# A change to a kernel

A Trainium2 kernel in raw Bass. Each change is traced through the code before it is run; then its result is given, and at the end why.

## The inputs

From the reference program:

~~~python
D_MODEL = 1024
BATCH = 1
SEQ = 1024
DEPTH = 1
DEC_BATCH = 8
DEC_SEQ = 1
PAST_LEN = 4096
PAGE_SIZE = 128
D_MIX = D_MODEL
NSA_WIDTH = D_MIX // 2
SSM_WIDTH = D_MIX - NSA_WIDTH
HEAD_DIM = 64
N_HEADS = NSA_WIDTH // HEAD_DIM
N_KV = 2
GQA = N_HEADS // N_KV
KV_WIDTH = N_KV * HEAD_DIM
N_BRANCH = 3
CMP_BLOCK = 32
SEL_BLOCK = 64
CMP_PER_SEL = SEL_BLOCK // CMP_BLOCK
N_SEL = 16
WINDOW = 512
WIN_QBLOCK = 128
SEL_QCHUNK = 32
SSM_GROUP = 16
N_SSM_GROUPS = SSM_WIDTH // SSM_GROUP
SSM_STATE = 64
N_BUCKETS = 32
MAX_DISTANCE = 128
N_MEM = 256
MEM_HEADS = 4
MEM_HEAD_DIM = 128
MEM_WIDTH = MEM_HEADS * MEM_HEAD_DIM
D_FF = -(-(8 * D_MODEL) // (3 * 256)) * 256
EPS = 1e-6
NEG = -1e30
TINY = 1e-30
FORCE = 1e4
SCALE = HEAD_DIM ** -0.5
MEM_SCALE = MEM_HEAD_DIM ** -0.5
OFF_KVC = NSA_WIDTH
OFF_KVS = OFF_KVC + 2 * KV_WIDTH
OFF_KVW = OFF_KVS + 2 * KV_WIDTH
OFF_GATE = OFF_KVW + 2 * KV_WIDTH
OFF_U = OFF_GATE + N_HEADS * N_BRANCH
IN_COLS = OFF_U + SSM_WIDTH
~~~

The reference program's inputs, by name, type and shape:

~~~text
x_prompt: float32 [1, 1024, 1024]
x_sample: float32 [8, 1, 1024]
cache_kv_cmp: float32 [1, 320, 128, 2, 2, 64]
cache_kv_sel: float32 [1, 320, 128, 2, 2, 64]
cache_kv_win: float32 [1, 8, 512, 2, 2, 64]
state_ssm_re: float32 [1, 8, 32, 64]
state_ssm_im: float32 [1, 8, 32, 64]
cache_mem_kv: float32 [1, 8, 256, 2, 4, 128]
page_table: int32 [8, 32]
mem_prompt: float32 [1, 256, 1024]
w_in: float32 [1, 1024, 1816]
w_out: float32 [1, 1024, 1024]
norm_g: float32 [1, 6, 1024]
grp_norm_g: float32 [1, 1024]
cmp_pos: float32 [1, 2, 32, 64]
cmp_proj: float32 [1, 2, 64, 64]
rel_bias: float32 [32, 8]
ssm_a_re: float32 [1, 32, 64]
ssm_a_im: float32 [1, 32, 64]
ssm_b_re: float32 [1, 32, 64, 16]
ssm_b_im: float32 [1, 32, 64, 16]
ssm_c_re: float32 [1, 32, 16, 64]
ssm_c_im: float32 [1, 32, 16, 64]
ssm_d: float32 [1, 512]
ssm_log_dt: float32 [1, 32]
glu_w: float32 [1, 512, 512]
glu_b: float32 [1, 512]
mem_norm_g: float32 [1, 1024]
xq: float32 [1, 1024, 512]
xkv: float32 [1, 1024, 1024]
xo: float32 [1, 512, 1024]
ffn_wi: float32 [1, 1024, 5632]
ffn_wo: float32 [1, 2816, 1024]
~~~

## The kernel

This version passes the check below. Parts that the changes do not touch are left out, as marked.

~~~python
from contextlib import ExitStack
from math import log, pi
import numpy as np
import concourse.bass as bass
from concourse import mybir
F32 = mybir.dt.float32
F32R = mybir.dt.float32r
I32 = mybir.dt.int32
U32 = mybir.dt.uint32
ALU = mybir.AluOpType
ACT = mybir.ActivationFunctionType
X = mybir.AxisListType.X
P = 128
D = 1024
KD = D // P
T = 1024
NT = T // P
DB = 8
TC = T + DB
# ... lines 20 to 49 left out
XH = 4
NM = 256
EPS = 1e-6
TINY = 1e-30
SC = HD ** -0.5
NEG = -1e30 / SC
FLOOR = -1e20 / SC
XSC = P ** -0.5
# ... lines 58 to 91 left out
TAIL = [("glu", 0), ("gT", 0), ("gT", 1), ("gT", 2)] + [("n0", i) for i in range(4)]
TAIL += [("glu", 1), ("gT", 3)] + [("n0", i) for i in range(4, NT)]
TAIL += [("wT", b) for b in range(DB)] + [("gT", 4), "wS", ("gT", 5), ("glu", 2), "wP", ("gT", 6), "wO", ("gT", 7), ("glu", 3)]
TAIL += [("gT", n) for n in range(8, 2 * DB)]
KV_AT = {4: 1, 8: 2, 13: 3, 18: 5, 22: 6, 26: 7}
# ... lines 97 to 102 stand in the diff
        if i <= NT:
            order.append((f"b{n}", i))
        if i == 1:
            order.append(("rs", n))
        if i >= LAG:
            order.append((f"f{n}", i - LAG))
    return order
def psum_plan():
    order = ["par"] + [("n1", i) for i in range(NT + 1)] + ["C", "h0"]
    order += [("in", m, c) for m in range(4, 6) for c in range(2)]
    order += [("mn", i) for i in range(2)]
    order += [("in", m, c) for m in range(6, 8) for c in range(2)]
    order += [("mk", c) for c in range(8)]
    order += [("SA", 0)]
    for j in range(NPAIR):
        order += ([("SA", j + 1)] if j + 1 < NPAIR else []) + [("SB", j)]
# ... lines 119 to 124 left out
    order += ["ys", "st"] + [("sst", q) for q in range(4)]
    n = len(attention_units())
    for a in range(n + AHEAD + 1):
        if a < n:
            order.append(("SC", a))
        if AHEAD <= a < n + AHEAD:
            order.append(("TR", a - AHEAD))
        if a > AHEAD:
            order.append(("PV", a - AHEAD - 1))
        order += BETWEEN.get(a, [])
    for key in TAIL:
        order += [key + (0,), key + (1,)] if key[0] == "glu" else [key]
    order += ["gS"] + [("ss", c) for c in range(2)] + ["gP", "gO", "oT0", "oT1"]
    order += [("n0", NT)]
    order += [("wo", m, c) for m in range(8) for c in range(2)]
# ... lines 140 to 150 stand in the diff
        if item[0] == "o":
            order += [("wf", item[1], item[2] + n, c) for n in range(2) for c in range(2)]
        else:
            order += [item + (c,) for c in range(2)]
    order += [("b3", i) for i in range(NT + 1)]
    return {k: n for n, k in enumerate(order)}
def hymba_step(nc, x_prompt, x_sample, cache_kv_cmp, cache_kv_sel, cache_kv_win, state_ssm_re, state_ssm_im,
               cache_mem_kv, page_table, mem_prompt, w_in, w_out, norm_g, grp_norm_g, cmp_pos, cmp_proj,
               rel_bias, ssm_a_re, ssm_a_im, ssm_b_re, ssm_b_im, ssm_c_re, ssm_c_im, ssm_d, ssm_log_dt,
               glu_w, glu_b, mem_norm_g, xq, xkv, xo, ffn_wi, ffn_wo,
               y_prompt, y_sample, p_kv_cmp, p_kv_sel, p_kv_win, p_ssm_re, p_ssm_im, p_mem_kv,
               s_kv_cmp, s_kv_sel, s_kv_win, s_ssm_re, s_ssm_im):
    U = psum_plan()
    AT = attention_units()
    ctx = ExitStack()
    with ctx:
        def sb(name, shape, dt=F32):
            return ctx.enter_context(nc.sbuf_tensor(name, shape, dt))
        def sem(name):
            return ctx.enter_context(nc.semaphore(name))
# ... lines 171 to 182 left out
        st = sb("st", [P, 64])
# ... lines 184 to 202 left out
        A = sb("A", [P, 49504])
        def at(first, *shape):
            n = int(np.prod(shape))
            v = A[:, first:first + n]
            if len(shape) == 2:
                v = v.rearrange("p (a b) -> p a b", b=shape[1])
            elif len(shape) == 3:
                v = v.rearrange("p (a b c) -> p a b c", b=shape[1], c=shape[2])
            elif len(shape) == 4:
                v = v.rearrange("p (a b c d) -> p a b c d", b=shape[1], c=shape[2], d=shape[3])
            return v
# ... lines 214 to 231 left out
        NS = 4
# ... lines 233 to 273 left out
        BT = at(18464, NH, T)
# ... lines 275 to 309 left out
        yT = at(37152, KD, TC)
        q2T = at(26720, XH, TC)
        mkv = at(30848, 2, D)
        mkT = at(46432, XH, NM)
        grow = at(45408, D)
        tb = at(45408, 4, D)
        ysum = [None, at(18496, TC), at(45408, TC)]
# ... lines 317 to 330 stand in the diff
        hL = exact("hL", 9216, KD, TC)
        hRaw = exact("hRaw", 9216, KD, TC, dt=F32)
        gH = exact("gH", 26720, FG, TC)
        gL = exact("gL", 26720 + FG * TC, FG, TC)
        gRaw = exact("gRaw", 26720 + FG * TC, FG, TC, dt=F32)
        wRaw = exact("wRaw", 33056, NS, KD * P, dt=F32)
        mAH = exact("mAH", 44896, 4, TC)
        mSH = exact("mSH", 22624, 4, TC)
        mH = [mAH[:, k] for k in range(4)] + [mSH[:, k] for k in range(4)]
        mRaw = [None] + [exact(f"mS{k}", 10208 + k * TC, TC, dt=F32) for k in range(4)]
        mAL = exact("mAL", 14336, 4, TC)
        mL = [mAL[:, k] for k in range(4)] + [exact(f"mSL{k}", 10208 + k * TC, TC) for k in range(4)]
# ... lines 343 to 347 left out
        def slot(key):
            s = U[key] % 4
            return PS[:, 2 * s:2 * s + 2, :].rearrange("p a b -> p (a b)")
        def chunked(key):
            s = U[key] % 4
# ... lines 353 to 358 stand in the diff
        w_loaded = [sem(f"w_loaded{s}") for s in range(NS)]
        consts = sem("consts")
        params = sem("params")
        x_in = [sem(f"x_in{s}") for s in range(NT + 1)]
# ... lines 363 to 373 left out
        y_sum = sem("y_sum")
        mem_stat = sem("mem_stat")
        on_stat = sem("on_stat")
        oF_ready = sem("oF_ready")
# ... lines 378 to 384 stand in the diff
        rt_ready = sem("rt_ready")
        kv_stored = [sem(f"kv_stored{s}") for s in range(2)]
        kv_ready = sem("kv_ready")
        prod_ready = sem("prod_ready")
# ... lines 389 to 426 left out
        grow_in = sem("grow_in")
        res_stat = sem("res_stat")
        res_sum = sem("res_sum")
        res_norm = sem("res_norm")
# ... lines 431 to 438 stand in the diff
        m_lo = sem("m_lo")
        ms_hi = sem("ms_hi")
        ms_lo = sem("ms_lo")
        mt_hi = sem("mt_hi")
# ... lines 443 to 455 left out
        def full(eng, key):
            eng.wait_ge(filled, U[key] + 1)
        def read_out(eng, key):
            eng.wait_ge(emptied[U[key] % 4], U[key] // 4 + 1)
        def free(ins, key):
            ins.then_inc(emptied[U[key] % 4], 1)
        class Own:
            def __init__(self, eng, s):
                self.eng, self.sem, self.n = eng, s, 0
            def step(self, ins):
                ins.then_inc(self.sem, 1)
                self.n += 1
            def settle(self):
                self.eng.wait_ge(self.sem, self.n)
            def then(self, ins):
                self.step(ins)
                self.settle()
        stream = []
        wi_, wo_ = w_in[0], w_out[0]
        def weights_in(m):
            c0 = m * P if m < 4 else OFF_U + (m - 4) * P
            stream.append((wi_[:, c0:c0 + P], KD, ("in", m, 1)))
        for m in range(4, 8):
            weights_in(m)
        for m in range(8):
            stream.append((xkv[0][:, m * P:(m + 1) * P], KD, ("mk", m)))
        first_q = len(stream)
        for m in range(4):
            weights_in(m)
        first_glu = len(stream)
        for m in range(2):
            stream.append((glu_w[0][:, m * P:(m + 1) * P], 4, ("glu", m, 1)))
        for m in range(2, 4):
            stream.append((glu_w[0][:, m * P:(m + 1) * P], 4, ("glu", m, 1)))
        first_wo = len(stream)
        for m in range(8):
# ... lines 492 to 497 stand in the diff
        first_ffn = len(stream)
        for item in ffn:
            if item[0] == "o":
                tiles = group_tiles(item[1])
                src = ffn_wo[0][tiles[0] * P:(tiles[-1] + 1) * P, item[2] * P:(item[2] + 2) * P]
                stream.append((src, len(tiles), None))
            else:
                c0 = item[1] * P + (DFF if item[0] == "u" else 0)
                stream.append((ffn_wi[0][:, c0:c0 + P], KD, None))
# ... lines 507 to 517 left out
        def _(sp):
            for i in range(NT + 1):
                c0, n = token_tile(i)
                src = x_prompt[0, c0:c0 + n, :] if i < NT else x_sample[:, 0, :]
                sp.dma_start(xin[0:n, i, :], src).then_inc(x_in[i], 16)
            def state_parameters():
                with nc.allow_non_contiguous_dma(reason="rows of 16 numbers"):
                    for part, src in enumerate((ssm_b_re, ssm_b_im)):
                        sp.dma_start(braw[:, part], src[0].rearrange("(j a) p i -> (a p) j i", a=2)).then_inc(b_in, 16)
# ... lines 527 to 529 left out
                for part, src in enumerate((state_ssm_re, state_ssm_im)):
                    sp.dma_start(h0row[0:DB, part], src[0].rearrange("b g p -> b (g p)")).then_inc(c_in, 16)
            def past_parameters():
                with nc.allow_non_contiguous_dma(reason="page numbers, one for each compressed block"):
                    for b in range(DB):
                        sp.dma_start(ptc[:, b:b + 1], bass.AP(page_table.tensor, b * NPAGE, [[1, NPAGE], [0, 4], [1, 1]])).then_inc(pt_in, 16)
                sp.dma_start(ptrow[:, :], bass.AP(page_table.tensor, 0, [[NPAGE, DB], [0, NH], [1, NPAGE]])).then_inc(pt_in, 16)
                for n in range(4):
                    for c in range(2):
                        sp.dma_start(posP[32 * n:32 * n + 32, c * P:(c + 1) * P].rearrange("l (g d) -> l g d", g=2),
                                     bass.AP(cmp_pos.tensor, c * CB * HD, [[HD, CB], [0, NKV], [1, HD]])).then_inc(pos_in, 16)
                sp.wait_ge(pblk_zero, 1)
                for c in range(2):
                    for h in range(2):
                        sp.dma_start(pblk[64 * h:64 * h + 64, c, 64 * h:64 * h + 64], cmp_proj[0, c]).then_inc(pos_in, 16)
            for it, (src, kt, _) in enumerate(stream):
                if it == 2:
                    state_parameters()
                    full(sp, ("n1", 1))
                    sp.dma_start(mrow, mem_prompt[0].rearrange("(i p) d -> p i d", p=P)).then_inc(mem_in, 16)
                if it == NS:
                    past_parameters()
                if it == first_q:
# ... lines 553 to 558 stand in the diff
                    sp.wait_ge(rows_saved, 64)
                    for b in range(DB):
                        sp.dma_start(bass.AP(s_kv_win.tensor, b * WIN * 256, [[256, WIN - 1], [1, 256]]),
                                     bass.AP(cache_kv_win.tensor, (b * WIN + 1) * 256, [[256, WIN - 1], [1, 256]])).then_inc(win_stored, 16)
                    sp.dma_start(bass.AP(s_kv_win.tensor, (WIN - 1) * 256, [[WIN * 256, DB], [1, 256]]), win_row).then_inc(win_stored, 16)
                    full(sp, ("SC", len(AT) - 1))
                elif it >= NS and not first_glu < it < first_glu + NS:
                    full(sp, stream[it - NS][2])
                if it == first_glu + 2:
                    sp.wait_ge(win_stored, 16 * (DB + 1))
                    for b in range(DB):
                        rows = s_kv_win[0, b].rearrange("(p r) c g d -> p r c (g d)", r=4)
                        sp.dma_start(wK[:, b], rows[:, :, 0]).then_inc(nbuf_in, 16)
                        sp.dma_start(wV[:, b], rows[:, :, 1]).then_inc(nbuf_in, 16)
                cols_ = src.shape[1]
                ring_slot = wRaw[:, it % NS] if it in split_number else wring[:, it % NS].rearrange("p k n -> p (k n)")
                sp.dma_start(ring_slot[:, 0:kt * cols_]
                             .rearrange("p (k n) -> p k n", n=cols_),
                             src.rearrange("(k p) n -> p k n", p=P)).then_inc(w_loaded[it % NS], 16)
        @block.tensor
        def _(pe):
            item = [0]
            def open_(key):
                if U[key] >= 4:
                    pe.wait_ge(emptied[U[key] % 4], U[key] // 4)
                return slot(key)
            def mm(out, lhsT, rhs, start=True, stop=True):
                return nc.tensor.matmul(out, lhsT=lhsT, rhs=rhs, start=start, stop=stop, skip_group_check=True)
            def tr(out, in_):
                b, n = in_.base_partition(), in_.shape[0]
                return nc.tensor.transpose(out, in_, ident[b:b + n, b:b + n])
# ... lines 590 to 592 left out
            def next_weights():
                it = item[0]
                item[0] += 1
                pe.wait_ge(w_loaded[it % NS], 16 * (it // NS + 1))
# ... lines 597 to 624 left out
            tr(s[:, 128:128 + NPAIR], drow[0:NPAIR]).then_inc(filled, 1)
# ... lines 626 to 684 left out
            for j in range(NPAIR):
# ... lines 686 to 693 left out
                mm(s[:, 528:528 + NC], Tm[j % 2], U2[:, j]).then_inc(filled, 1)
# ... lines 695 to 707 left out
            mm(s[0:32, 32:32 + P], csum[:, 1], pblk[:, 1]).then_inc(filled, 1)
# ... lines 709 to 732 left out
            tr(s[0:32, 0:P], H[:, NC].rearrange("p a j -> p (a j)")).then_inc(filled, 1)
# ... lines 734 to 739 left out
            def compressed_branch(key):
# ... lines 741 to 749 left out
                elif key[0] == "sP":
# ... lines 751 to 754 left out
                    mm(s[:, P:2 * P], summ[:, b, P:2 * P], pblk[:, 1]).then_inc(filled, 1)
# ... lines 756 to 763 left out
                elif key == "sps":
                    pe.wait_ge(pc_ready, 1)
                    s = open_(key)
                    mm(s[0:64, 0:P], same[:, :], Pc[0:64]).then_inc(filled, 1)
                elif key == "scT":
                    s = open_(key)
                    tr(s[:, 0:64], Pc[0:64]).then_inc(filled, 1)
# ... lines 771 to 776 left out
                elif key == "ix1":
                    pe.wait_ge(phys_ready, 1)
                    s = open_(key)
                    tr(s[0:SLOTS, 0:64], phys[0:64, 0:SLOTS]).then_inc(filled, 1)
                elif key == "ix2":
                    read_out(pe, "ix1")
                    s = open_(key)
                    mm(s[0:SL, 0:64], spread[:, :], p15[0:SLOTS]).then_inc(filled, 1)
# ... lines 785 to 955 left out
            def residual(n):
# ... lines 957 to 959 left out
                for i in range(NT + 1 + LAG):
# ... lines 961 to 969 left out
                    if i >= LAG:
# ... lines 971 to 974 left out
                        for k in range(KD):
                            ins = tr(s[:, k * P:k * P + r], tb[0:r, t % 4, k * P:(k + 1) * P])
# ... lines 977 to 986 left out
            for h in range(XH):
                for i in range(2):
                    ins = tr(s[:, (2 * h + i) * P:(2 * h + i + 1) * P], mkv[:, i, h * P:(h + 1) * P])
            ins.then_inc(filled, 1)
# ... lines 991 to 1026 stand in the diff
                    for h in range(XH):
                        ins = mm(s[:, h * NM:(h + 1) * NM], q2T[:, h, i * P:(i + 1) * P], mkT[:, h])
# ... lines 1029 to 1035 stand in the diff
                    ins.then_inc(filled, 1)
                if i >= 3:
                    t = i - 3
                    read_out(pe, ("XT", t))
                    s = open_(("XO", t))
                    for h in range(XH):
                        for c in range(2):
# ... lines 1043 to 1049 stand in the diff
            residual(2)
            pe.wait_ge(h_lo, NT + 1)
            for it, tile in enumerate(ffn):
                pe.wait_ge(w_lo, NWO + it + 1)
                wh, wl = wH[it % 2], wL[it % 2]
# ... lines 1055 to 1083 left out
        def _(pool):
# ... lines 1085 to 1117 left out
            g.tensor_copy(dtrow[0:NPAIR].rearrange("j (a p) -> j a p", a=2),
                          dt2[:, :].unsqueeze(2).to_broadcast([NPAIR, 2, 64])).then_inc(consts, 1)
# ... lines 1120 to 1194 left out
            def gather(n):
                b, gg = n // 2, n % 2
                col = b * 8 + 4 * gg
                pool.indirect_dma_start(out=gring[n % 3][0:SL], out_offset=None, in_=pool_s,
                                        in_offset=bass.IndirectOffsetOnAxis(ap=line[:, col:col + 1], axis=0))\
# ... lines 1200 to 1206 left out
                full(pool, ("gT", n - 3))
                pool.wait_ge(vs_ready, n - 2)
                gather(n)
            full(pool, ("gT", 2 * DB - 1))
            pool.wait_ge(vs_ready, 2 * DB)
# ... lines 1212 to 1227 stand in the diff
                dst = y_prompt[0, i * P:(i + 1) * P] if i < NT else y_sample[:, 0]
                pool.dma_start(dst, x1[0:n, i]).then_inc(stored, 16)
            pool.wait_ge(stored, 16 * (NT + 1))
            pool.wait_ge(mkv_out, 16)
# ... lines 1232 to 1237 left out
        def _(act):
            own = Own(act, act_own)
            a_ = nc.scalar
            def f(out, in_, func=ACT.Copy, **kw):
                return a_.activation(out, in_, func, **kw)
# ... lines 1243 to 1251 left out
            act.dma_start(drow[0:NPAIR].rearrange("j (l c) -> j l c", l=L4),
                          bass.AP(ssm_d.tensor, 0, [[32, NPAIR], [0, L4], [1, 32]])).then_inc(params, 16)
            act.wait_ge(consts, 4)
            def mean_square(i):
# ... lines 1256 to 1258 left out
                f(st[0:n, 16 + i:17 + i], st[0:n, i:i + 1], ACT.Sqrt, scale=1.0 / D, bias=eps_c[0:n]).then_inc(rt_ready, 1)
# ... lines 1260 to 1262 left out
            f(prm[:, 0], cols[:, 104:120], ACT.Exp).then_inc(s5_fun, 1)
            act.wait_ge(s5_arg, 2)
            f(prm[:, 2], prm[:, 1], ACT.Exp).then_inc(s5_fun, 1)
# ... lines 1266 to 1268 left out
            for i in range(2):
                own.then(f(junk2, mrow[:, i], ACT.Square, accum_out=st[:, i:i + 1]))
                f(st[:, 16 + i:17 + i], st[:, i:i + 1], ACT.Sqrt, scale=1.0 / D, bias=eps_c[:, :]).then_inc(mem_stat, 1)
# ... lines 1272 to 1311 left out
            for i in range(NT + 1):
# ... lines 1313 to 1319 left out
                f(kvst[0:n, i % 2, 0:KVC], slot(("kv", i))[0:n, 0:KVC]).then_inc(kv_ready, 1)
# ... lines 1321 to 1346 left out
            act.sem_inc(states_staged, 1)
# ... lines 1348 to 1353 left out
            act.sem_inc(states_staged, 1)
            def softmax_rows(n, src_ready, stat, x, s, scale=SC):
                act.wait_ge(src_ready, n)
                f(x, x, ACT.Exp, bias=st[0:s, 33:34], scale=scale, accum_out=st[0:s, 34:35]).then_inc(stat, 1)
# ... lines 1358 to 1374 left out
            def weights_hi(n):
                item, it = split[n]
                act.wait_ge(w_loaded[it % NS], 16 * (it // NS + 1))
# ... lines 1378 to 1380 left out
                f(parts_at(n)[0][:, 0:size], wRaw[:, it % NS, 0:size]).then_inc(w_hi, 1)
# ... lines 1382 to 1393 left out
            for a in range(n_at + AHEAD + 1):
# ... lines 1395 to 1398 left out
                if a < n_at and br == 0:
                    act.wait_ge(c_raw, i + 1)
                    f(Pm[:, a % NPM, 0:NH * nk], Pm[:, a % NPM, 0:NH * nk], ACT.Exp, scale=SC).then_inc(exp_ready, 1)
                elif a < n_at:
                    r = a % 8 + (40 if br == 2 and i >= 4 else 0)
                    read_out(act, ("SC", a))
                    f(Pm[:, a % NPM, 0:nk], Pm[:, a % NPM, 0:nk], ACT.Exp, bias=st[:, r:r + 1], scale=-1.0,
                      accum_out=st[:, 16 + a % 8:17 + a % 8]).then_inc(exp_ready, 1)
# ... lines 1407 to 1416 left out
            def glu_out(m):
                for c in range(2):
                    key = ("glu", m, c)
                    full(act, key)
                    if c == 0:
                        ins = f(oF[:, m, 0:2 * CH].rearrange("p (a n) -> p a n", a=2), chunked(key), ACT.Sigmoid,
                                bias=cols[:, 64 + m:65 + m])
# ... lines 1424 to 1426 left out
            def output_square(i):
# ... lines 1428 to 1430 left out
                f(st[0:n, c + 1:c + 2], st[0:n, c:c + 1], ACT.Sqrt, scale=1.0 / 512, bias=eps_c[0:n]).then_inc(on_stat, 1)
# ... lines 1432 to 1459 left out
            for c in range(2):
                key = ("ss", c)
                full(act, key)
                if c == 0:
                    ins = f(RS[:, 0:2 * CH].rearrange("p (a n) -> p a n", a=2), chunked(key), ACT.Sqrt,
                            scale=1.0 / 512, bias=eps_c[:, :])
# ... lines 1466 to 1471 left out
            for k in range(4):
                f(mH[k][:, 0:T].rearrange("p (i t) -> p i t", t=P), oNT[:, :, k]).then_inc(m_hi, 1)
# ... lines 1474 to 1486 left out
            f(mAH[:, :, T:TC], oST).then_inc(mt_hi, 1)
# ... lines 1488 to 1491 left out
            def gained_out(stage, n, m):
# ... lines 1493 to 1508 left out
                act.sem_inc(y_sq, 1)
            def residual(n):
# ... lines 1511 to 1522 left out
                free(f(st[0:DB, 16 + NT:17 + NT], slot(("rs", n))[0:DB, NT:NT + 1], ACT.Sqrt, scale=1.0 / D,
                       bias=eps_c[0:DB]), ("rs", n))
                def scaled(i):
# ... lines 1526 to 1529 left out
                    f(tb[0:r, i % 4], x1[0:r, i], scale=st[0:r, 25 + i % 4:26 + i % 4]).then_inc(res_norm, 1)
                for i in range(NT + 1):
# ... lines 1532 to 1534 left out
                    f(st[0:r, 48 + i:49 + i], st[0:r, 32 + i:33 + i], ACT.Sqrt, scale=1.0 / D,
                      bias=eps_c[0:r]).then_inc(res_stat2, 1)
# ... lines 1537 to 1544 left out
            def last_residual():
                full(act, ("wf", NGRP - 1, 7, 1))
                act.dma_start(grow, bass.AP(norm_g.tensor, 5 * D, [[0, P], [1, D]])).then_inc(grow_in, 16)
                for i in range(NT + 1):
                    r = token_tile(i)[1]
                    full(act, ("b3", i))
                    own.then(f(junkR[0:r], slot(("b3", i))[0:r], ACT.Square, accum_out=st[0:r, i:i + 1]))
                    f(st[0:r, 16 + i:17 + i], st[0:r, i:i + 1], ACT.Sqrt, scale=1.0 / D, bias=eps_c[0:r]).then_inc(res_stat, 1)
            residual(1)
            full(act, "mT")
# ... lines 1555 to 1571 stand in the diff
                    for h in range(XH):
# ... lines 1573 to 1584 stand in the diff
            for it, item in enumerate(ffn):
                if it + 1 < FFN_ITEMS:
                    weights_hi(NWO + it + 1)
                n = item[1] % FG
                if item[0] == "g":
# ... lines 1590 to 1593 left out
                    free(f(gRaw[:, n, 2 * CH:TC], chunked(item + (1,))[:, 0], ACT.Silu), item + (1,))
                elif item[0] == "u":
# ... lines 1596 to 1599 left out
        def _(dve):
# ... lines 1601 to 1626 left out
            def normalise(i):
# ... lines 1628 to 1630 left out
                v.tensor_scalar(xin[0:n, i], xin[0:n, i], st[0:n, 32 + i:33 + i], None, ALU.mult).then_inc(xn_ready, 1)
# ... lines 1632 to 1657 left out
            dve.sem_inc(s5_arg, 1)
# ... lines 1659 to 1702 left out
            for i in range(2):
                dve.wait_ge(mem_stat, i + 1)
                own.then(v.reciprocal(st[:, 32 + i:33 + i], st[:, 16 + i:17 + i]))
                v.tensor_scalar(mrow[:, i], mrow[:, i], st[:, 32 + i:33 + i], None, ALU.mult).then_inc(mem_norm, 1)
# ... lines 1707 to 1723 left out
            def states_in(m):
# ... lines 1725 to 1732 left out
                v.tensor_copy(uS[:, m], uTm[:, m % 2, T:TC]).then_inc(uT_ready, 1)
# ... lines 1734 to 1747 left out
            dve.sem_inc(s5_built, 1)
# ... lines 1749 to 1751 left out
            dve.sem_inc(u_moved, 1)
# ... lines 1753 to 1823 left out
            dve.sem_inc(s5_states, 1)
            dve.sem_inc(hs_ready, 1)
# ... lines 1826 to 1851 left out
            dve.sem_inc(y_ready, 1)
            def softmax_in(out, x, bias, release=None):
# ... lines 1854 to 1858 left out
                v.tensor_scalar(st[0:64, 33:34], st[0:64, 32:33], -SC, None, ALU.mult).then_inc(pw_raw, 1)
# ... lines 1860 to 1864 left out
            def weigh_line(n):
# ... lines 1866 to 1869 left out
                tt(r, r, posB.rearrange("p r (c d) -> p (r c) d", c=2).unsqueeze(2)
                   .to_broadcast([P, 2 * ROWS, NKV, HD])).then_inc(weighted, 1)
            def add_line(n):
# ... lines 1873 to 1880 left out
                if k == 3:
                    read_out(dve, key)
                    dve.sem_inc(summ_ready, 1)
            def compressed_branch(key):
# ... lines 1885 to 1891 left out
                elif key == "sps":
# ... lines 1893 to 1915 left out
                    v.tensor_reduce(phys[0:64, 0:SLOTS], onehot[0:64], X, ALU.add).then_inc(phys_ready, 1)
                elif key == "ix2":
# ... lines 1918 to 1920 left out
                    dve.sem_inc(line_ready, 1)
# ... lines 1922 to 1932 left out
            for a in range(n_at + AHEAD + 1):
# ... lines 1934 to 1948 left out
                if a < n_at:
# ... lines 1950 to 1971 left out
                    else:
                        bias = BT[:, h, x0 + k0:x0 + k0 + nk]
                        if br == 2 and i >= 4:
                            own.then(v.tensor_tensor_reduce(out=Pm[:, a % NPM, 0:P], in0=s[:, 0:P], in1=far[:, h],
                                                            scale=-SC, scalar=start, op0=ALU.add, op1=ALU.min,
                                                            accum_out=mx))
                            start, done, bias = mx, P, bias[:, P:]
                        free(v.tensor_tensor_reduce(out=Pm[:, a % NPM, done:nk], in0=s[:, done:nk], in1=bias, scale=-SC,
                                                    scalar=start, op0=ALU.add, op1=ALU.min,
                                                    accum_out=mx if not done else st[:, 40 + r:41 + r]), key)
# ... lines 1982 to 2020 left out
            def output_scale(i):
# ... lines 2022 to 2025 left out
                v.tensor_scalar(src, src, st[0:n, c + 2:c + 3], None, ALU.mult).then_inc(on_ready, 1)
# ... lines 2027 to 2074 left out
            dve.sem_inc(oF_ready, 1)
# ... lines 2076 to 2081 left out
            def weights_lo(n):
                item, it = split[n]
# ... lines 2084 to 2086 left out
                tt(wl[:, 0:size], wRaw[:, it % NS, 0:size], wh[:, 0:size], ALU.subtract).then_inc(w_lo, 1)
# ... lines 2088 to 2120 left out
            tt(mAL[:, :, T:TC], oST, mAH[:, :, T:TC], ALU.subtract).then_inc(m_lo, 1)
# ... lines 2122 to 2133 left out
            def residual(n):
# ... lines 2135 to 2140 left out
                def add(i):
# ... lines 2142 to 2147 left out
                    dve.sem_inc(res_sum, 1)
                def inverse(i):
# ... lines 2150 to 2153 left out
                    v.reciprocal(st[0:r, 25 + i % 4:26 + i % 4], st[0:r, 48 + i:49 + i]).then_inc(res_inv, 1)
# ... lines 2155 to 2175 left out
            def last_residual():
                dve.wait_ge(grow_in, 16)
                for i in range(NT + 1):
# ... lines 2179 to 2181 left out
                    own.then(v.reciprocal(st[0:r, 9 + i % 2:10 + i % 2], st[0:r, 16 + i:17 + i]))
                    if i >= 2:
                        dve.wait_ge(out_ready, i - 1)
                    free(v.scalar_tensor_tensor(dtmp[0:r, i % 2], slot(key)[0:r], st[0:r, 9 + i % 2:10 + i % 2], grow[0:r],
                                                ALU.mult, ALU.mult), key)
                    read_out(dve, key)
                    tt(x1[0:r, i], x1[0:r, i], dtmp[0:r, i % 2], ALU.add).then_inc(out_ready, 1)
            residual(1)
# ... lines 2190 to 2208 stand in the diff
                    full(dve, key)
                    b0 = 4 * (i % 3)
                    own.then(v.tensor_reduce(st[:, 32 + b0:36 + b0], slot(key).rearrange("p (h n) -> p h n", h=XH), X, ALU.max))
                    v.tensor_scalar(st[:, b0:b0 + 4], st[:, 32 + b0:36 + b0], -XSC, None, ALU.mult).then_inc(px_raw, 1)
                if 1 <= i <= NT:
# ... lines 2214 to 2216 left out
                    own.then(v.reciprocal(st[:, 48 + b0:52 + b0], st[:, 16 + b0:20 + b0]))
                    px = Px[:, t % 3].rearrange("p (h n) -> p h n", h=XH)
                    tt(px, px, bcast(st[:, 48 + b0:52 + b0], [P, XH, NM])).then_inc(px_ready, 1)
                if i >= 3:
                    t = i - 3
# ... lines 2222 to 2227 stand in the diff
            weights_lo(NWO)
            for it, item in enumerate(ffn):
                if it + 1 < FFN_ITEMS:
                    weights_lo(NWO + it + 1)
                if item[0] == "u":
                    n = item[1] % FG
                    for c in range(2):
# ... lines 2235 to 2238 left out
                        else:
                            w, s = gRaw[:, n, 2 * CH:TC], chunked(item + (1,))[:, 0]
# ... lines 2241 to 2243 left out
                    dve.sem_inc(g_prod, 1)
# ... lines 2245 to 2283 left out
~~~

## The check

Each version is built for the chip and then run in the instruction-level simulator with its race detector on. The run must end, and the outputs must be finite and agree with the reference within bounds. A version can fail by a data race, a semaphore race, a deadlock, NaN or inf, wrong values, a read of memory that it has not written, or a refusal by the build. The simulator fills memory that was never written with NaN and refuses most reads of bytes that still belong to an earlier tile. The race detector takes semaphore waits and drains, with what follows from them, as order. Queue order serves between TensorE's matmuls and transposes, except in the row-tile case below; on another engine it does not order a compute instruction's write after an earlier compute instruction's read, whatever the distance. It also counts as data races, when nothing orders them, two engines on one PSUM bank and 32-partition quadrant, reads included; two matmuls from different row tiles of one tiling mode into one bank and quadrant; and two Pool instructions in which different Q7 cores both read or both write the same 16 partitions, the cores being counted from each operand's start partition. A wait on an engine's compute instruction covers its earlier compute instructions. Most reads of SBUF or PSUM bytes last written under another tensor's name are refused, padding included.

## Change 1, to the kernel above

~~~diff
--- before.py
+++ after.py
@@ -97,6 +97,8 @@
 def unit_number(i, h, br):
     return i * (2 * NH + 1) + (2 * h + br if br else 0)
 LAG = 3
+SAMPLE_MEM = {0: ["xR"], NT: ["xS"], NT + 2: ["xP", "xO", "xD"]}
+MEM_SUMS = {3: [0], 4: [1], 5: [2, 3], 6: [4, 5], 7: [6, 7]}
 def residual_plan(n):
     order = []
     for i in range(NT + 1 + LAG):
@@ -140,11 +142,11 @@
     order += residual_plan(1)
     order += ["mT"]
     order += [("xq", m, c) for m in range(4) for c in range(2)]
-    order += [("xT", b) for b in range(DB)] + ["xS", "xP", "xO"]
     for i in range(NT + 3):
         order += [("XS", i)] if i < NT else []
         order += [("XT", i - 2)] if 2 <= i < NT + 2 else []
         order += [("XO", i - 3)] if i >= 3 else []
+        order += SAMPLE_MEM.get(i, [])
     order += [("xo", m, c) for m in range(8) for c in range(2)]
     order += residual_plan(2)
     for item in ffn_items():
@@ -317,14 +319,16 @@
         ysq = [None, at(19528, 2, TC), at(46440, 2, TC)]
         Px = at(10272, 3, XH * NM)
         PTx = at(13344, 2, XH * NM)
-        kst = [at(c, 2, 512) for c in (14368, 15392, 10272, 11296, 12320, 13344)]
-        NKB = 6
-        qxz = at(16416, XH, DB, 32)
+        kst = [at(c, 2, 512) for c in (9216, 15392, 16416, 41248, 42272, 43296, 44320, 45408)]
+        qB = at(37152, DB, XH * P)
+        kq = [at(47456, 2, XH, P), at(48480, 2, XH, P)]
+        sMem = at(17760, 2, DB * XH)
+        qrow = at(17824, XH * P)
+        oMem = at(47456, 2 * XH * P)
         mrow = at(0, 2, D)
         memT = at(2048, KD, NM)
         mkv_new = at(8224, 2, D)
         Vm = at(18464, DB, 2, 512)
-        kTm = at(37152, DB, XH, NM)
         Pxs = at(17440, NM)
         PTxs = at(17440 + 256, 2, 32)
         hH = exact("hH", 18464, KD, TC)
@@ -353,6 +357,7 @@
             return PS[:, 2 * s:2 * s + 2, 0:CH]
         bias_dram = nc.dram_tensor("bias_by_distance", [NH, VL], F32, kind="Internal").ap()
         win_row = nc.dram_tensor("new_window_row", [DB, 256], F32, kind="Internal").ap()
+        q_row = nc.dram_tensor("sample_memory_queries", [DB, XH * P], F32, kind="Internal").ap()
         sel_row = nc.dram_tensor("new_selected_row", [DB, 256], F32, kind="Internal").ap()
         filled = sem("filled")
         emptied = [sem(f"emptied{s}") for s in range(4)]
@@ -378,7 +383,6 @@
         mkv_out = sem("mkv_out")
         mkv_in = sem("mkv_in")
         weighted = sem("weighted")
-        qxz_zero = sem("qxz_zero")
         b_in = sem("b_in")
         c_in = sem("c_in")
         xn_ready = sem("xn_ready")
@@ -431,8 +435,15 @@
         mem_in = sem("mem_in")
         mem_norm = sem("mem_norm")
         vm_in = sem("vm_in")
-        kst_in = [sem(f"kst_in{s}") for s in range(NKB)]
-        qxz_ready = sem("qxz_ready")
+        kst_in = [sem(f"kst_in{s}") for s in range(DB)]
+        qrow_ready = sem("qrow_ready")
+        qrow_out = sem("qrow_out")
+        qB_in = sem("qB_in")
+        kq_ready = sem("kq_ready")
+        kq_summed = sem("kq_summed")
+        sx_raw = sem("sx_raw")
+        sx_ready = sem("sx_ready")
+        oMem_ready = sem("oMem_ready")
         px_raw = sem("px_raw")
         px_ready = sem("px_ready")
         m_hi = sem("m_hi")
@@ -492,6 +503,7 @@
             stream.append((wo_[:, m * P:(m + 1) * P], KD, ("wo", m, 1)))
         for m in range(4):
             stream.append((xq[0][:, m * P:(m + 1) * P], KD, ("xq", m, 1)))
+        first_xo = len(stream)
         for m in range(8):
             stream.append((xo[0][:, m * P:(m + 1) * P], 4, ("xo", m, 1)))
         ffn = ffn_items()
@@ -553,6 +565,12 @@
                     sp.wait_ge(s5_built, 1)
                     sp.wait_ge(u_moved, 1)
                     sp.dma_start(wkv, wi_[:, NH * HD:OFF_U].rearrange("(k p) n -> p k n", p=P)).then_inc(wkv_in, 16)
+                if it == first_xo + NS:
+                    sp.wait_ge(qrow_ready, 1)
+                    sp.dma_start(q_row, qrow[0:DB]).then_inc(qrow_out, 16)
+                    sp.wait_ge(qrow_out, 16)
+                    sp.dma_start(qB.rearrange("p b c -> p (b c)"),
+                                 bass.AP(q_row.tensor, 0, [[0, P], [1, DB * XH * P]])).then_inc(qB_in, 16)
                 if it - NS in split_number:
                     sp.wait_ge(w_lo, split_number[it - NS] + 1)
                 elif it == first_glu:
@@ -991,36 +1009,45 @@
             for i in range(NT - 3, NT + 1):
                 read_out(pe, ("f1", i))
             dense("xq", range(4), [KD], lambda k: hT[:, k])
-            for b in range(DB):
-                pe.wait_ge(kst_in[b % NKB], 16 * (b // NKB + 1))
-                s = open_(("xT", b))
-                for h in range(XH):
+            def sample_memory(key):
+                if key == "xR":
+                    for m in range(XH):
+                        read_out(pe, ("xq", m, 1))
+                    s = open_(key)
+                    for h in range(XH):
+                        ins = tr(s[0:DB, h * P:(h + 1) * P], q2T[:, h, T:TC])
+                    ins.then_inc(filled, 1)
+                elif key == "xS":
+                    pe.wait_ge(kq_summed, DB)
+                    s = open_(key)
                     for i in range(2):
-                        ins = tr(s[:, (2 * h + i) * P:(2 * h + i + 1) * P], kst[b % NKB][:, i, h * P:(h + 1) * P])
-                ins.then_inc(filled, 1)
-            for b in range(DB - 4, DB):
-                read_out(pe, ("xT", b))
-            pe.wait_ge(qxz_ready, 1)
-            s = open_("xS")
-            for b in range(DB):
-                for h in range(XH):
-                    ins = mm(s[0:32, 0:NM], qxz[:, h, b], kTm[:, b, h], b + h == 0, b + h == DB + XH - 2)
-            ins.then_inc(filled, 1)
-            pe.wait_ge(px_ready, 1)
-            s = open_("xP")
-            for i in range(2):
-                ins = tr(s[:, i * 32:(i + 1) * 32], Pxs[0:32, i * P:(i + 1) * P])
-            ins.then_inc(filled, 1)
-            read_out(pe, "xP")
-            pe.wait_ge(vm_in, 16 * DB)
-            s = open_("xO")
-            for b in range(DB):
-                for h in range(XH):
+                        ins = tr(s[0:32, i * P:(i + 1) * P], sMem[:, i])
+                    ins.then_inc(filled, 1)
+                elif key == "xP":
+                    pe.wait_ge(sx_ready, 1)
+                    s = open_(key)
                     for i in range(2):
-                        ins = mm(s[:, h * DB + b:h * DB + b + 1], Vm[:, b, i, h * P:(h + 1) * P],
-                                 PTxs[:, i, b * XH + h:b * XH + h + 1], i == 0, i == 1)
-            ins.then_inc(filled, 1)
+                        ins = tr(s[:, i * 32:(i + 1) * 32], Pxs[0:32, i * P:(i + 1) * P])
+                    ins.then_inc(filled, 1)
+                elif key == "xO":
+                    read_out(pe, "xP")
+                    pe.wait_ge(vm_in, 16 * DB)
+                    s = open_(key)
+                    for a in range(2):
+                        for i in range(2):
+                            for j in range(4):
+                                ins = mm(s[32 * j:32 * j + 32, a * 512:(a + 1) * 512], PTxs[:, i], Vm[:, 4 * a + j, i],
+                                         i == 0, i == 1)
+                    ins.then_inc(filled, 1)
+                elif key == "xD":
+                    pe.wait_ge(oMem_ready, 1)
+                    s = open_(key)
+                    for n in range(2 * XH):
+                        ins = tr(s[:, n * P:(n + 1) * P], oMem[:, n * P:(n + 1) * P])
+                    ins.then_inc(filled, 1)
             read_out(pe, "mT")
+            for m in range(XH):
+                read_out(pe, ("xq", m, 0))
             for i in range(NT + 3):
                 if i < NT:
                     s = open_(("XS", i))
@@ -1029,7 +1056,7 @@
                     ins.then_inc(filled, 1)
                 if 2 <= i < NT + 2:
                     t = i - 2
-                    pe.wait_ge(px_ready, t + 2)
+                    pe.wait_ge(px_ready, t + 1)
                     s = open_(("XT", t))
                     for c in range(8):
                         ins = tr(s[:, c * P:(c + 1) * P], Px[:, t % 3, c * P:(c + 1) * P])
@@ -1043,7 +1070,9 @@
                             ins = mm(s[:, h * P:(h + 1) * P], mkv[:, c, 512 + h * P:512 + (h + 1) * P],
                                      PTx[:, t % 2, (2 * h + c) * P:(2 * h + c + 1) * P], c == 0, c == 1)
                     ins.then_inc(filled, 1)
-            read_out(pe, "xO")
+                for key in SAMPLE_MEM.get(i, []):
+                    sample_memory(key)
+            read_out(pe, "xD")
             for i in range(NT - 2, NT):
                 read_out(pe, ("XO", i))
             dense("xo", range(8), [4], lambda k: q2T[:, k])
@@ -1212,16 +1241,24 @@
             pool.wait_ge(mkv_out, 16)
             pool.dma_start(mkv, p_mem_kv[0, 0].rearrange("(i p) c h d -> p i (c h d)", p=P)).then_inc(mkv_in, 16)
             full(pool, ("wo", 7, 1))
-            g.memset(qxz, 0.0).then_inc(qxz_zero, 1)
             for b in range(DB):
-                if b >= NKB:
-                    full(pool, ("xT", b - NKB))
+                if b == 3:
+                    full(pool, ("b1", NT))
+                if b == 7:
+                    full(pool, ("f1", NT))
                 kv = cache_mem_kv[0, b].rearrange("(i p) c h d -> p i c (h d)", p=P)
-                pool.dma_start(kst[b % NKB], kv[:, :, 0]).then_inc(kst_in[b % NKB], 16)
+                pool.dma_start(kst[b], kv[:, :, 0]).then_inc(kst_in[b], 16)
             full(pool, ("xq", XH - 1, 1))
             for b in range(DB):
                 kv = cache_mem_kv[0, b].rearrange("(i p) c h d -> p i c (h d)", p=P)
                 pool.dma_start(Vm[:, b], kv[:, :, 1]).then_inc(vm_in, 16)
+            pool.wait_ge(qB_in, 16)
+            for b in range(DB):
+                pool.wait_ge(kst_in[b], 16)
+                if b >= 2:
+                    pool.wait_ge(kq_summed, b - 1)
+                g.tensor_tensor(kq[b % 2].rearrange("p i h d -> p i (h d)"), kst[b],
+                                qB[:, b].unsqueeze(1).to_broadcast([P, 2, XH * P]), ALU.mult).then_inc(kq_ready, 1)
             for i in range(NT + 1):
                 n = token_tile(i)[1]
                 pool.wait_ge(out_ready, i + 1)
@@ -1555,17 +1592,27 @@
             free(f(mkT.rearrange("p h n -> p (h n)"), slot("mT")), "mT")
             for m in range(4):
                 dense_out("xq", m, q2T[:, m])
-            for b in range(DB):
-                full(act, ("xT", b))
-                free(f(kTm[:, b].rearrange("p h n -> p (h n)"), slot(("xT", b))), ("xT", b))
-            act.wait_ge(px_raw, 1)
-            free(f(Pxs[0:32], slot("xS")[0:32, 0:NM], ACT.Exp, bias=st[0:32, 33:34], scale=XSC,
-                   accum_out=st[0:32, 34:35]), "xS")
-            full(act, "xP")
-            free(f(PTxs.rearrange("p a c -> p (a c)"), slot("xP")[:, 0:64]), "xP")
-            for i in range(NT + 2):
+            def sample_memory(key):
+                if key == "xR":
+                    full(act, key)
+                    f(qrow[0:DB], slot(key)[0:DB, 0:XH * P]).then_inc(qrow_ready, 1)
+                    act.wait_ge(qrow_ready, 1)
+                    act.sem_inc(emptied[U[key] % 4], 1)
+                elif key == "xS":
+                    act.wait_ge(sx_raw, 1)
+                    free(f(Pxs[0:32], slot(key)[0:32, 0:NM], ACT.Exp, bias=st[0:32, 45:46], scale=XSC,
+                           accum_out=st[0:32, 46:47]), key)
+                elif key == "xP":
+                    full(act, key)
+                    free(f(PTxs.rearrange("p a c -> p (a c)"), slot(key)[:, 0:64]), key)
+                elif key == "xO":
+                    full(act, key)
+                    f(oMem, slot(key)).then_inc(oMem_ready, 1)
+                    act.wait_ge(oMem_ready, 1)
+                    act.sem_inc(emptied[U[key] % 4], 1)
+            for i in range(NT + 3):
                 if i < NT:
-                    act.wait_ge(px_raw, i + 2)
+                    act.wait_ge(px_raw, i + 1)
                     if i >= 3:
                         full(act, ("XT", i - 3))
                     b0 = 4 * (i % 3)
@@ -1573,12 +1620,14 @@
                         ins = f(Px[:, i % 3, h * NM:(h + 1) * NM], slot(("XS", i))[:, h * NM:(h + 1) * NM], ACT.Exp,
                                 bias=st[:, b0 + h:b0 + h + 1], scale=XSC, accum_out=st[:, 16 + b0 + h:17 + b0 + h])
                         free(ins, ("XS", i)) if h == XH - 1 else own.step(ins)
-                if i >= 2:
+                if 2 <= i < NT + 2:
                     t = i - 2
                     full(act, ("XT", t))
                     if t >= 2:
                         full(act, ("XO", t - 2))
                     free(f(PTx[:, t % 2], slot(("XT", t))), ("XT", t))
+                for key in SAMPLE_MEM.get(i, []):
+                    sample_memory(key)
             residual(2)
             act.wait_ge(mkv_out, 16)
             weights_hi(NWO)
@@ -2190,19 +2239,22 @@
             for m in range(4):
                 for c in range(2):
                     read_out(dve, ("xq", m, c))
-            dve.wait_ge(qxz_zero, 1)
-            for h in range(XH):
-                own.step(v.tensor_copy(qxz[:, h].rearrange("p b c -> p (b c)")[:, h::36], q2T[:, h, T:TC]))
-            own.settle()
-            dve.sem_inc(qxz_ready, 1)
-            full(dve, "xS")
-            own.then(v.tensor_reduce(st[0:32, 32:33], slot("xS")[0:32, 0:NM], X, ALU.max))
-            v.tensor_scalar(st[0:32, 33:34], st[0:32, 32:33], -XSC, None, ALU.mult).then_inc(px_raw, 1)
-            read_out(dve, "xS")
-            own.then(v.reciprocal(st[0:32, 36:37], st[0:32, 34:35]))
-            v.tensor_scalar(Pxs[0:32], Pxs[0:32], st[0:32, 36:37], None, ALU.mult).then_inc(px_ready, 1)
-            full(dve, "xO")
-            free(v.tensor_copy(q2T[:, :, T:TC], slot("xO")[:, 0:32].rearrange("p (h b) -> p h b", h=XH)), "xO")
+            def sample_memory(key):
+                if key == "xS":
+                    full(dve, key)
+                    own.then(v.tensor_reduce(st[0:32, 44:45], slot(key)[0:32, 0:NM], X, ALU.max))
+                    v.tensor_scalar(st[0:32, 45:46], st[0:32, 44:45], -XSC, None, ALU.mult).then_inc(sx_raw, 1)
+                elif key == "xP":
+                    read_out(dve, "xS")
+                    own.then(v.reciprocal(st[0:32, 47:48], st[0:32, 46:47]))
+                    v.tensor_scalar(Pxs[0:32], Pxs[0:32], st[0:32, 47:48], None, ALU.mult).then_inc(sx_ready, 1)
+                elif key == "xD":
+                    full(dve, key)
+                    for a in range(2):
+                        for h in range(XH):
+                            c = a * (XH * P + 4 * XH) + h * (P + 1)
+                            ins = v.tensor_copy(q2T[:, h, T + 4 * a:T + 4 * a + 4], slot(key)[:, c:c + 109:36])
+                            free(ins, key) if a and h == XH - 1 else own.step(ins)
             for i in range(NT + 3):
                 if i < NT:
                     key = ("XS", i)
@@ -2222,6 +2274,11 @@
                     key = ("XO", t)
                     full(dve, key)
                     free(v.tensor_copy(q2T[:, :, t * P:(t + 1) * P], slot(key)[:, 0:512].rearrange("p (h n) -> p h n", h=XH)), key)
+                for b in MEM_SUMS.get(i, []):
+                    dve.wait_ge(kq_ready, b + 1)
+                    v.tensor_reduce(sMem[:, :, XH * b:XH * (b + 1)], kq[b % 2], X, ALU.add).then_inc(kq_summed, 1)
+                for key in SAMPLE_MEM.get(i, []):
+                    sample_memory(key)
             for m in range(1, 8):
                 add_squares(2, m)
             residual(2)
~~~

### Trace

**1. Hunks in order.**
- Plan constants: `SAMPLE_MEM`, `MEM_SUMS`. PSUM keys `("xT", b)` go; `xR`, `xS`, `xP`, `xO`, `xD` enter the loop at i = 0, 8, 10.
- Memory: eight `kst` buffers; new `qB`, `kq`, `sMem`, `qrow`, `oMem`; `qxz`, `kTm` removed.
- DRAM `q_row`; semaphores swapped.
- SP: query round trip at `it == first_xo + NS`.
- PE: sample work through `sample_memory`; px_ready count t+1.
- Pool: memset removed, `kst` loads gated, eight multiplies.
- ACT and DVE: `sample_memory`, loop to NT+3, px_raw count i+1, `kq` reductions, st columns 44 to 47.

**2. Do the new buffers collide with each other?** In floats: kst0 9216–10240, Px 10272–13344, PTx 13344–15392, kst1 to 16416, kst2 to 17440, Pxs to 17696, PTxs to 17760, sMem to 17824, qrow to 18336, Vm 18464–26656, q2T 26720–30848, mkv to 32896, wRaw 33056–37152, qB 37152–41248, kst3–6 to 45344, kst7 45408–46432, mkT to 47456, kq to 49504. `A` has 49504. `oMem` is 47456–48480, on kq[0] only. All are disjoint otherwise and inside `A`.

**3. Who held those bytes before?** kst0 lies on `mkv_new` (8224–10272); Pool runs `pool.wait_ge(mkv_out, 16)` first, and the tail overlaps `mS0` at 10208, which `full(pool, ("wo", 7, 1))` covers. kst1, kst2, sMem and qrow lie in mAL (14336–18464), whose readers end with wo. kst3–6 lie on yT (37152–45408): the loads from b = 3 follow `full(pool, ("b1", NT))`, after PE's last transpose of yT. kst7 is on tb slot 0 and kq on slots 2 and 3: `full(pool, ("f1", NT))` precedes both. qB also lies on yT; its DMA follows `qrow_ready`, which follows xR on PE, after b1. Layouts on left-out lines (junkR, x1, hT) cannot be checked.

**4. Plan against issue order.** PE per trip: XS, XT, XO, then `SAMPLE_MEM` keys; the plan has the same order. At i=0: XS0, xR; i=1: XS1; i=2: XS2, XT0; i=3: XS3, XT1, XO0. With XS0 numbered 0, XS3 is 5 and reuses xR's slot, which ACT releases by `act.sem_inc(emptied[U[key] % 4], 1)` after its own `qrow_ready` wait. The copy is complete by then.

**5. Does the query round trip deadlock?** SP reaches `first_xo + NS` after waiting for ("xq", 0..3, 1), all before xR on PE. It waits qrow_ready, stores, waits qrow_out 16, then loads qB, so the DRAM read follows the write. Only then does it wait for ("xo", 0, 1). ACT's xR needs nothing later than XS0 and xR. No cycle.

**6. Pool and DVE over kq.** Pool b=0 and 1 run freely; b=2 waits kq_summed 1, b=7 waits 6. DVE at i=3 waits kq_ready 1, at i=4 2, at i=5 3 and 4, at i=7 7 and 8. While DVE does 2 at i=5, Pool needs only 1; for 3 it needs 2, just supplied. After i=7 kq_summed is 8, exactly what xS on PE awaits at i=8. It progresses.

**7. Operands of the multiply.** Out [128,2,512], in0 [128,2,512], in1 qB row broadcast over i; SBUF only, legal for Pool. All start at partition 0, so Q7 cores keep their own partitions. The reduction takes [128,2,4,128] to `sMem[:, :, 4b:4b+4]`, [128,2,4], fp32.

**8. Tail trips.** Number XT6=0, XO5=1, xS=2, XT7=3, XO6=4, XO7=5, xP=6, xO=7, xD=8. xO reuses XT7's slot (ACT, i=9); xD reuses XO6's (DVE, i=9); xP reuses xS's, released by ACT's exp. ACT's exp follows `sx_raw`, after DVE's max, so no bank is shared in time. At i=10 DVE copies XO7, waits read_out xS, scales Pxs, raises sx_ready; PE xP, ACT PTxs, PE xO, ACT oMem, PE xD, DVE copies. Each wait has an earlier producer; ACT's loop now reaches i=10.

**9. Is oMem safe over kq[0]?** ACT writes it after sx_raw, a DVE instruction after every reduction; Pool's kq[0] write (b=6) precedes its reduction. xO fills all 128 partitions by 1024 columns (j in 0..3, a in 0..1), so nothing unwritten is copied.

**10. xO legality.** lhsT `PTxs[:, i]` is [128,32], rhs 512 fp32 columns, output partitions 32j: one bank, column tiles at 0/32/64/96, as the Trainium skill on TensorE allows. All have K=128, so no differing row tiles. Each (a, j) group closes before another opens in its bank and quadrant; the PSUM skill makes zero regions per bank and quadrant, so neighbours' bits survive.

**11. Diagonal indices.** Batch 4a+j, head h sits at row 32j+4(4a+j)+h = 36j+16a+h, column block a·512+h·128. After transposing: column 528a+129h+36j. The code's `c = a * (XH * P + 4 * XH) + h * (P + 1)`, step 36, matches; the last is 528+387+108 = 1023. The slice has four elements.

**12. Could the st columns clash?** Prompt max columns reach 43 (32+8+3) and reciprocals start at 48. Columns 44–47 are free here.

**13. Waits removed.** DVE's old chain ordered PE's reads of q2T; PE now has read_out for ("xq", m, 1) at xR and ("xq", m, 0) before the loop. One correction to that order: `sample_memory` is only defined before the loop and xR runs inside it, after XS0, so XS0 has just the c=0 waits printed. Its columns 0–127 are in c=0 (two chunks CH wide; column T onward is in c=1). The c=1 waits come at xR, before XS1, so all later tiles are covered. px_raw and px_ready lost exactly one increment each, matched by i+1 and t+1. read_out("xD") replaces xO's, and xD's release is DVE's final q2T write.

**14. Afterwards.** ysq[2] (46440–48504) overlaps oMem; ACT writes it after full of an xo key, after xD. Stage-two yT over qB and kst likewise follows kq_summed 8 through PE. The semaphore total grows by about nine; whether it stays within the limit cannot be summed from the printed lines.

**15. Weighing.** No fault found. The riskiest access is oMem over kq[0], closed by `act.wait_ge(sx_raw, 1)`; next is kst0 at 9216, closed by mkv_out and wo as far as printed. Residual doubt rests on left-out layouts and the builder's handling of column tile 96. The forecast is a pass.

Verdict before the run: it passes the check (chance of passing: 77 in 100).

### Result

The version passed the check. It also gave the right result on a Trainium2 chip.

## Why change 1 passed

A near version failed with a data race:

~~~text
RaceCondition: Single-core race (core 0)
WRITE(A) without proper synchronization with prior op WRITE(A) that updates kst_in0 to 16, but this WRITE only waited on kst_in0 >= 0. The prior op is SDMA packets on SWDGE queue 0 (qPoolDynamic) engines 0,1,2,3,4,5,6,7,8,9,10,11,12,13,14,15 (#112 on engine 0).
Prior Instruction I-12205 :  PL DMACopy wait:S[filled]>=639 out=[dt.float32@A_set+14368:[[49504, 128], [512, 2], [1, 512]]] in=[dt.float32@in_cache_mem_kv_set:[[1024, 128], [131072, 2], [1, 512]]] queue=qPoolDynamic mode=Copy oob_is_err=True cce_op=AluOpType.bypass single_packet=False ant_dge_precooked=False  update:S[kst_in0]+=16
[cut]
~~~

From that version to this one:

~~~diff
--- before.py
+++ after.py
@@ -320,5 +320,5 @@
         Px = at(10272, 3, XH * NM)
         PTx = at(13344, 2, XH * NM)
-        kst = [at(c, 2, 512) for c in (14368, 15392, 16416, 41248, 42272, 43296, 44320, 45408)]
+        kst = [at(c, 2, 512) for c in (9216, 15392, 16416, 41248, 42272, 43296, 44320, 45408)]
         qB = at(37152, DB, XH * P)
         kq = [at(47456, 2, XH, P), at(48480, 2, XH, P)]
~~~

The weak point is memory: eight key buffers now stay live into the prompt loop. `kst[0]` is loaded early, but Pool multiplies from it only after `qB_in`, which follows xR. Nothing else may write those bytes in between.

In the passing version `kst[0]` occupies floats 9216–10240. `Px` starts at 10272 and `PTx` covers 13344–15392, so the loop's writes never reach it. An earlier owner, `mkv_new` (8224–10272), is closed by `pool.wait_ge(mkv_out, 16)`; mS0's overlap from 10208 is closed by `full(pool, ("wo", 7, 1))`.

The near version differs only in that first address. At 14368, two blocks of 512 floats end at 15392, exactly `PTx[:, 1]` (13344 + 1024). The message names I-12205, Pool's DMA into A+14368 that raises `kst_in0`, and a later write that "only waited on kst_in0 >= 0". That write's name is cut; it is likely ACT's `f(PTx[:, t % 2], slot(("XT", t)))` at t = 1. At t = 1 ACT waits there on the XT key alone (its XO wait begins at t = 2), and only Pool waits on `kst_in[b]`.

The rule comes from the message: a write after a DMA's write to the same bytes needs that DMA's semaphore, or something ordered behind it. In the passing version the address removes the overlap.

The trace in hindsight. The forecast was right. Step 2 decided it: it laid `kst0` at 9216–10240 clear of `Px` and `PTx`, and step 3 closed its earlier owners `mkv_new` and `mS0`. The final weighing put oMem first and kst0 second; the near run shows that kst0's address was a real danger.

Step 14 is false in "about nine": the semaphores gain eight `kst_in` and eight others (`qrow_ready` to `oMem_ready`) and lose six `kst_in`, `qxz_zero` and `qxz_ready`, a net eight.

Steps 3 and 14 rested partly on left-out lines, among them the b1 transposes that read yT, and the stage-two writers of ysq and yT. The pass settles column tile 96, the semaphore limit and those layouts for the simulator; the chip run gave the right result.

To carry over. When a change keeps loaded buffers live across an existing loop, compare each buffer's start and end with every scratch slot that the loop writes, odd-numbered slots included, and check that any overlapping writer is ordered behind the load's semaphore and the buffer's last read.
